# Key and group-0 value projections as 512-column units accumulated over two contraction halves in five PSUM banks

A Trainium2 kernel in raw Bass, reviewed for correctness before it was run.

## The reference

~~~python
import math
import jax
import jax.numpy as jnp
from jax import lax
import numpy as np
D_MODEL = 1024
BATCH = 1
SEQ = 512
DEPTH = 1
DEC_BATCH = 8
DEC_SEQ = 8
PAST_LEN = 2048
PAGE_SIZE = 128
A_GROUPS = ((128, 1), (512, 4), (2048, 16))
A_HEADS = 4
A_HEAD_DIM = 128
A_QKV = len(A_GROUPS) * A_HEADS * A_HEAD_DIM
A_OUT = A_HEADS * A_HEAD_DIM
Q_BLOCK = 128
R_HEADS = 4
R_KEY_DIM = 128
R_VAL_DIM = 256
R_QK = R_HEADS * R_KEY_DIM
R_V = R_HEADS * R_VAL_DIM
R_CHUNK = 128
ROPE_BASE = 10000.0
EPS = 1e-5
NEG_INF = -1e30
DEEPNORM_ALPHA = (2 * DEPTH) ** 0.25
DEEPNORM_BETA = (8 * DEPTH) ** -0.25
SPLIT_SIZES = (A_QKV, A_QKV, A_QKV, A_OUT, R_QK, R_QK, R_V, R_V, D_MODEL, D_MODEL)
D_IN = sum(SPLIT_SIZES)
SPLIT_POINTS = tuple(int(s) for s in np.cumsum(SPLIT_SIZES)[:-1])
kernel_name = 'dilated_retention_hybrid_step'
def alibi_slopes(n):
    return jnp.exp2(-8.0 * jnp.arange(1, n + 1, dtype=jnp.float32) / n)
def rotary(x, pos):
    half = x.shape[-1] // 2
    inv = 1.0 / (ROPE_BASE ** jnp.linspace(0.0, 1.0, half, dtype=jnp.float32))
    ang = pos.astype(jnp.float32)[:, None] * inv[None, :]
    cos = jnp.cos(ang)[None, :, None, :]
    sin = jnp.sin(ang)[None, :, None, :]
    x1, x2 = x[..., :half], x[..., half:]
    return jnp.concatenate([x1 * cos - x2 * sin, x1 * sin + x2 * cos], axis=-1)
def dilated_mixture_attention(q, ext_k, ext_v, buf_lens):
    B, T, G, H, dh = q.shape
    qb = Q_BLOCK if T % Q_BLOCK == 0 else T
    n_blk = T // qb
    slopes = alibi_slopes(G * H).reshape(G, H)
    scale = dh ** -0.5
    def block(bi):
        t0 = bi * qb
        qblk = lax.dynamic_slice_in_dim(q, t0, qb, axis=1).astype(jnp.float32)
        lses, outs = [], []
        for g, (w, d) in enumerate(A_GROUPS):
            nk = w // d + 1
            dist = jnp.arange(nk, dtype=jnp.int32) * d
            idx = buf_lens[g] + t0 + jnp.arange(qb, dtype=jnp.int32)[:, None] - dist[None, :]
            valid = idx >= 0
            idx = jnp.maximum(idx, 0)
            kg = jnp.take(ext_k[g], idx, axis=1).astype(jnp.float32)
            vg = jnp.take(ext_v[g], idx, axis=1).astype(jnp.float32)
            s = (jnp.einsum('bqhd,bqkhd->bhqk', qblk[:, :, g], kg) * scale
                 - slopes[g][None, :, None, None] * dist.astype(jnp.float32)[None, None, None, :])
            s = jnp.where(valid[None, None], s, NEG_INF)
            lse = jax.nn.logsumexp(s, axis=-1)
            p = jnp.exp(s - lse[..., None])
            outs.append(jnp.einsum('bhqk,bqkhd->bqhd', p, vg))
            lses.append(lse)
        wts = jax.nn.softmax(jnp.stack(lses, axis=0), axis=0)
        return jnp.einsum('gbhq,gbqhd->bqhd', wts, jnp.stack(outs, axis=0))
    o = lax.map(block, jnp.arange(n_blk, dtype=jnp.int32))
    return o.transpose(1, 0, 2, 3, 4).reshape(B, T, H, dh)
def retention_chunkwise(q, k, v, s0):
    B, T, H, dk = q.shape
    dv = v.shape[-1]
    c = R_CHUNK if T % R_CHUNK == 0 else T
    n = T // c
    lg = jnp.log1p(-jnp.exp2(-5.0 - jnp.arange(H, dtype=jnp.float32)))
    i = jnp.arange(c, dtype=jnp.float32)
    diff = i[:, None] - i[None, :]
    causal = diff >= 0
    dmat = jnp.where(causal[None], jnp.exp(jnp.where(causal, diff, 0.0)[None] * lg[:, None, None]), 0.0)
    q_decay = jnp.exp((i[:, None] + 1.0) * lg[None, :])
    k_decay = jnp.exp((c - 1.0 - i)[:, None] * lg[None, :])
    chunk_decay = jnp.exp(c * lg)
    def to_chunks(a):
        return a.reshape(B, n, c, H, a.shape[-1]).transpose(1, 0, 2, 3, 4)
    def step(S, qkv):
        qc, kc, vc = qkv
        att = jnp.einsum('bihd,bjhd->bhij', qc, kc) * dmat[None]
        o = (jnp.einsum('bhij,bjhe->bihe', att, vc)
             + jnp.einsum('bihd,bhde->bihe', qc, S) * q_decay[None, :, :, None])
        S = (chunk_decay[None, :, None, None] * S
             + jnp.einsum('bjhd,bjhe->bhde', kc * k_decay[None, :, :, None], vc))
        return S, o
    S, o = lax.scan(step, s0, (to_chunks(q), to_chunks(k), to_chunks(v)))
    return o.transpose(1, 0, 2, 3, 4).reshape(B, T, H, dv), S
def hybrid_layer(x, pos0, bufs, s0, w_in, w_pa, w_pb, w_o, gn_g, ln_g, ln_b):
    B, T, _ = x.shape
    G = len(A_GROUPS)
    h = x @ w_in
    qa, ka, va, za, qr, kr, vr, zr, ga, gb = jnp.split(h, SPLIT_POINTS, axis=-1)
    qa = qa.reshape(B, T, G, A_HEADS, A_HEAD_DIM)
    ka = ka.reshape(B, T, G, A_HEADS, A_HEAD_DIM)
    va = va.reshape(B, T, G, A_HEADS, A_HEAD_DIM)
    ext_k, ext_v, lens, new_bufs = [], [], [], []
    for g, (w, d) in enumerate(A_GROUPS):
        kv_new = jnp.stack([ka[:, :, g], va[:, :, g]], axis=2)
        if bufs is None:
            kv_all = kv_new
            lens.append(0)
        else:
            kv_all = jnp.concatenate([bufs[g].astype(kv_new.dtype), kv_new], axis=1)
            lens.append(bufs[g].shape[1])
        ext_k.append(kv_all[:, :, 0])
        ext_v.append(kv_all[:, :, 1])
        keep = min(w, kv_all.shape[1])
        new_bufs.append(kv_all[:, kv_all.shape[1] - keep:])
    o_a = dilated_mixture_attention(qa, ext_k, ext_v, lens)
    pos = pos0 + jnp.arange(T, dtype=jnp.int32)
    qr = rotary(qr.reshape(B, T, R_HEADS, R_KEY_DIM).astype(jnp.float32), pos)
    kr = rotary(kr.reshape(B, T, R_HEADS, R_KEY_DIM).astype(jnp.float32), pos) * (R_KEY_DIM ** -0.5)
    vr = vr.reshape(B, T, R_HEADS, R_VAL_DIM).astype(jnp.float32)
    o_r, s_new = retention_chunkwise(qr, kr, vr, s0.astype(jnp.float32))
    mu = jnp.mean(o_r, axis=-1, keepdims=True)
    var = jnp.mean(jnp.square(o_r - mu), axis=-1, keepdims=True)
    o_r = ((o_r - mu) * lax.rsqrt(var + EPS)).reshape(B, T, R_V) * gn_g.astype(jnp.float32)
    y_a = (jax.nn.silu(za) * o_a.reshape(B, T, A_OUT).astype(x.dtype)) @ w_pa
    y_b = (jax.nn.silu(zr) * o_r.astype(x.dtype)) @ w_pb
    out = (jax.nn.sigmoid(ga) * y_a + jax.nn.sigmoid(gb) * y_b) @ w_o
    z = (DEEPNORM_ALPHA * x + out).astype(jnp.float32)
    zm = jnp.mean(z, axis=-1, keepdims=True)
    zv = jnp.mean(jnp.square(z - zm), axis=-1, keepdims=True)
    y = ((z - zm) * lax.rsqrt(zv + EPS) * ln_g.astype(jnp.float32) + ln_b.astype(jnp.float32)).astype(x.dtype)
    return y, new_bufs[0], new_bufs[1], new_bufs[2], s_new.astype(x.dtype)
def setup_inputs(seed: int = 0) -> dict:
    key = jax.random.key(seed)
    ks = jax.random.split(key, 16)
    f32 = jnp.float32
    x_prompt = jax.random.normal(ks[0], (BATCH, SEQ, D_MODEL), f32)
    x_sample = jax.random.normal(ks[1], (DEC_BATCH, DEC_SEQ, D_MODEL), f32)
    caches = [jax.random.normal(ks[2 + g], (DEC_BATCH, min(w, PAST_LEN), 2, A_HEADS, A_HEAD_DIM), f32)
              for g, (w, _) in enumerate(A_GROUPS)]
    state_ret = 0.5 * jax.random.normal(ks[5], (DEC_BATCH, R_HEADS, R_KEY_DIM, R_VAL_DIM), f32)
    offs = np.concatenate([[0], np.cumsum(SPLIT_SIZES)])
    col_scale = np.ones((D_IN,), np.float32)
    col_scale[offs[2]:offs[3]] = DEEPNORM_BETA
    col_scale[offs[6]:offs[7]] = DEEPNORM_BETA
    w_in = jax.random.normal(ks[6], (D_MODEL, D_IN), f32) * (D_MODEL ** -0.5) * jnp.asarray(col_scale)
    w_pa = jax.random.normal(ks[7], (A_OUT, D_MODEL), f32) * (A_OUT ** -0.5) * DEEPNORM_BETA
    w_pb = jax.random.normal(ks[8], (R_V, D_MODEL), f32) * (R_V ** -0.5) * DEEPNORM_BETA
    w_o = jax.random.normal(ks[9], (D_MODEL, D_MODEL), f32) * (D_MODEL ** -0.5) * DEEPNORM_BETA
    gn_g = 1.0 + 0.02 * jax.random.normal(ks[10], (R_V,), f32)
    ln_g = 1.0 + 0.02 * jax.random.normal(ks[11], (D_MODEL,), f32)
    ln_b = 0.02 * jax.random.normal(ks[12], (D_MODEL,), f32)
    return {'x_prompt': x_prompt, 'x_sample': x_sample,
            'cache_kv_w128': caches[0], 'cache_kv_w512': caches[1], 'cache_kv_w2048': caches[2],
            'state_ret': state_ret,
            'w_in': w_in, 'w_pa': w_pa, 'w_pb': w_pb, 'w_o': w_o,
            'gn_g': gn_g, 'ln_g': ln_g, 'ln_b': ln_b}
def reference(x_prompt, x_sample, cache_kv_w128, cache_kv_w512, cache_kv_w2048, state_ret,
              w_in, w_pa, w_pb, w_o, gn_g, ln_g, ln_b):
    y_p, x_p = x_prompt, x_prompt
    y_s, x_s = x_sample, x_sample
    for layer in range(DEPTH):
        s0_p = jnp.zeros((x_p.shape[0], R_HEADS, R_KEY_DIM, R_VAL_DIM), jnp.float32)
        y_p, kv128_p, kv512_p, kv2048_p, ret_p = hybrid_layer(
            x_p, 0, None, s0_p, w_in, w_pa, w_pb, w_o, gn_g, ln_g, ln_b)
        y_s, kv128_s, kv512_s, kv2048_s, ret_s = hybrid_layer(
            x_s, PAST_LEN, (cache_kv_w128, cache_kv_w512, cache_kv_w2048), state_ret,
            w_in, w_pa, w_pb, w_o, gn_g, ln_g, ln_b)
        x_p, x_s = y_p, y_s
    return (y_p, y_s, kv128_p, kv512_p, kv2048_p, ret_p, kv128_s, kv512_s, kv2048_s, ret_s)
_drawn_inputs = setup_inputs
def setup_inputs(seed=0):
    import zlib
    import numpy as np
    out = dict(_drawn_inputs(seed))
    spreads = {}
    factors = {}
    for name, (base, spread) in spreads.items():
        noise = np.random.default_rng([zlib.crc32(name.encode()), seed]).standard_normal(out[name].shape)
        drawn = base * np.exp(spread * noise) if base else spread * noise
        out[name] = jnp.asarray(drawn.astype(out[name].dtype))
    for name, factor in factors.items():
        out[name] = (out[name] * factor).astype(out[name].dtype)
    return out
~~~

## The kernel before

This version passed the check below.

Parts that the change does not touch are left out, as marked.

~~~python
import math
from contextlib import ExitStack
import numpy as np
import concourse.bass as bass
from concourse import mybir
F32 = mybir.dt.float32
F32R = mybir.dt.float32r
ALU = mybir.AluOpType
ACT = mybir.ActivationFunctionType
AX = mybir.AxisListType
P = 128
D_MODEL, D_IN = 1024, 10240
KT_N = D_MODEL // P
SEQ, DEC_B, DEC_T = 512, 8, 8
NS = DEC_B * DEC_T
NTOK = NS + SEQ
QBLK = SEQ // P
TT = QBLK + 1
HALF = NTOK // 2
NPAIR = NS + NTOK
GROUPS = ((128, 1), (512, 4), (2048, 16))
G, H, DH = 3, 4, 128
RH, RK, RV = 4, 128, 256
A_QKV, A_OUT = G * H * DH, H * DH
OFF_Q, OFF_K, OFF_V = 0, A_QKV, 2 * A_QKV
OFF_ZA = 3 * A_QKV
OFF_QR = OFF_ZA + A_OUT
OFF_KR = OFF_QR + RH * RK
OFF_VR = OFF_KR + RH * RK
OFF_ZR = OFF_VR + RH * RV
OFF_GA = OFF_ZR + RH * RV
OFF_GB = OFF_GA + D_MODEL
SCALE = DH ** -0.5
EPS = 1e-5
ALPHA = 2 ** 0.25
PAST = 2048
MASKED = -1e32
CW = 256
HW = KT_N * CW // 2
A_CH, B_CH, C_CH = 6, 2, 2
UD, TD = 5, 6
# ... lines 42 to 44 left out
ZR_UNIT = 23
A_UNITS = 27
B_UNITS = 10
A_TG, B_TG = 12, 10
U_B = H * A_UNITS
TG_B = TD + H * A_TG
TB_B = H * A_TG // 2
A_COPY_B = 5
D_COPY_B = A_COPY_B - 2
QUAD = P // H
TURNED = H * DEC_T
KTILES, TILES = 5, 13
KEYT = 3
VTILES = TILES + 1
OWN = G * DEC_T
OWN_AT, FAR_AT = 2 * P, 2 * P + OWN
COLS = FAR_AT + P
Q_VARIANTS = G + 4
SLOTS = ((0, 5), (5, 9), (9, 13))
KEY_BANK = (2, 3, 0, 2, 3)
FAR_Q = DEC_T // 2
FAR_PIECE = 8
FAR_PIECES = 64 // FAR_PIECE
ND_W = (384, 384, 256, 256)
ND_O = (0, 384, 768, 1024)
BLOCKS = ((2, 1, 1), (2, 1, 1), (3, 2, 2), (3, 2, 2))
PROB_GROUP = (4, 5, 6, 8)
_W = [("ident", P), ("slopes", 12), ("cos", TT * 64), ("sin", TT * 64), ("dmats", RH * NS), ("bias", COLS), ("kdec", RH * TT),
# ... lines 73 to 77 left out
NCONST = _o
NHEAD = 2 * P
# ... lines 80 to 129 left out
    put("kdec", kd)
    put("cdec", np.broadcast_to(np.stack([np.exp(P * lg), np.exp(DEC_T * lg)], 1), (P, RH, 2)))
    put("bmask", (i[:NS, None] // DEC_T == np.arange(DEC_B)[None]).astype(np.float32))
    nd = np.zeros((P, sum(ND_W)), np.float32)
    for n in range(4):
        w, d = GROUPS[max(0, n - 1)]
        j = np.arange(ND_W[n])
        if n < 2:
            dist = 2 * i[:, None] + n + P - j[None, :]
        else:
            dist = 2 * (i[:, None] + P - j[None, :])
        ok = (dist >= 0) & (dist <= w) & (dist % d == 0)
        nd[:, ND_O[n]:ND_O[n] + ND_W[n]] = np.where(ok, -dist, MASKED)
    return c, nd
WARM = 16
EARLY = 2
STATE_AT = (0, 4, 2, 6)
EARLY_GATES = 2
OUT_UNITS = ([(n, t) for n in range(2) for t in range(TT)]
             + [(2, 0), (2, 1), (3, 0), (2, 4), (3, 1), (2, 2), (3, 4), (3, 2), (2, 3), (3, 3)])
FINISHED = [t for n, t in OUT_UNITS if n == 3]
X_ORDER = [(0, 1), (1, 2), (None, 0), (2, 3), (3, 4), (4, 5), (5, 6), (6, 7), (7, 2)]
def unit_bank(u):
    return (u + (u >= ZR_UNIT)) % 2
class Links:
    def __init__(self, eng, sem):
        self.eng, self.sem, self.base, self.n, self.turn, self.per = eng, sem, 0, 0, None, 0
    def enter(self, turn, per):
        self.base, self.turn, self.per, self.n = self.base + self.n, turn, per, 0
    def leave(self, turns):
        assert self.n == self.per, f"links per turn: {self.n}, not {self.per}"
        self.base, self.turn, self.n = self.base + turns * self.per, None, 0
    def after(self, ins):
        ins.then_inc(self.sem, 1)
        self.n += 1
        v = self.base + self.n
        self.eng.wait_ge(self.sem, v if self.turn is None else self.turn * self.per + v)
def bass_hybrid_step(nc, x_prompt, x_sample, cache128, cache512, cache2048, state_ret, w_in, w_pa, w_pb, w_o,
# ... lines 168 to 172 left out
    with ExitStack() as ctx:
        def sb(name, shape, dt=F32, scope=ctx):
            return scope.enter_context(nc.sbuf_tensor(name, shape, dt))
        def sem(name):
            return ctx.enter_context(nc.semaphore(name))
        bank = [ctx.enter_context(nc.psum_tensor(f"bank{b}", [P, 512], F32)) for b in range(8)]
# ... lines 179 to 189 left out
        sb("pad_u", [P, 8])
        def const(name, parts=P):
            o, w = COL[name]
            return con[0:parts, o:o + w]
# ... lines 194 to 221 left out
        fscr = nc.dram_tensor("fscr", (H, DEC_T, 2 * DEC_B, 64), F32, kind="Internal").ap()
# ... lines 223 to 331 left out
        CREDIT = [(w_low, 2), (unit_done, 5), (unit_free, 3), (gate_free, 2), (tg_done, 6), (score_free, 1),
# ... lines 333 to 339 left out
        def _(sp):
            def load_half(c, s, pieces):
                sp.wait_ge(w_low, c * 2 + s + 1)
                settle(sp)
                for dst, src in pieces:
                    sp.dma_start(dst, src).then_inc(w_in_s[s], 16 * (2 // len(pieces)))
            def columns(c, offs, width, which=(0, 1)):
                for s in which:
                    dst = wraw[s].rearrange("p (k n) -> p k n", n=CW)
                    src = w_in.rearrange("(k p) n -> p k n", p=P)[:, 4 * s:4 * s + 4, :]
                    if width == CW:
                        pieces = [(dst, src[:, :, bass.ds(offs[0], CW)])]
                    else:
                        pieces = [(dst[:, :, n * width:(n + 1) * width], src[:, :, bass.ds(offs[n], width)])
                                  for n in range(2)]
                    load_half(c, s, pieces)
            half_x = D_MODEL // 2
            for s in range(2):
                if s == 0:
                    sp.dma_start(con[:, 0:P], consts[:, 0:P]).then_inc(ident_in, 16)
                sp.dma_start(xn[:, 0:QBLK, s * half_x:(s + 1) * half_x],
                             x_prompt[0].rearrange("(t p) d -> p t d", p=P)[:, :, s * half_x:(s + 1) * half_x])\
                    .then_inc(x_in[s], 16)
                if s == 0:
                    sp.dma_start(xn[0:NS, QBLK, :], x_sample.rearrange("b t d -> (b t) d")).then_inc(x_in[2], 16)
                    sp.wait_ge(credits, 1)
                columns(0, (OFF_K, OFF_K + 512), DH, (s,))
            def rows(g, b, lo, n):
                w = GROUPS[g][0]
                src = caches[g][b].rearrange("s c h d -> s (c h d)")[DEC_T:w]
                dst = kv_s[g][b].rearrange("s c h d -> s (c h d)")[0:w - DEC_T]
                sp.dma_start(dst[bass.ds(lo, n), :], src[bass.ds(lo, n), :]).then_inc(copied, 16)
            def far_keys(h, half):
                if half == 0:
                    sp.wait_ge(far_summed, h * FAR_PIECES + FAR_PIECES)
                    settle(sp)
                src = caches[2].rearrange("b (n m q) c h e -> q (b n) m c (h e)", q=16, n=2)
                for q in range(half * FAR_Q, (half + 1) * FAR_Q):
                    sp.dma_start(far[q:P:DEC_T, :, :], src[q, :, :, 0, bass.ds(h * DH, DH)])\
                        .then_inc(far_in, 16)
            def stage_a(h, last, first=False):
                cols = [(OFF_K + 1024, OFF_V), (OFF_Q, OFF_Q + 512), (OFF_Q + 1024, OFF_ZA), (OFF_V + 512, OFF_V + 1024)]
                for j, (a, b) in enumerate(cols):
                    columns(h * A_CH + (j + 1), (h * DH + a, h * DH + b), DH)
                    if j == 0 and first:
                        sp.dma_start(con[:, P:NCONST], consts[:, P:NCONST]).then_inc(con_in, 16)
                    elif j == 0:
                        rows(2, 0, h * 510, 510)
                    elif j < 3:
                        far_keys(h, j - 1)
                    else:
                        rows(2, 1, h * 510, 510)
                columns(h * A_CH + 5, (h * RV + OFF_ZR,), CW)
                rows(2, 2, h * 510, 510)
                if first:
                    rows(2, 0, 0, 510)
                if last:
                    columns(C0_B, (OFF_QR, OFF_KR), RK)
                else:
                    columns(h * A_CH + 6, (h * DH + (DH + OFF_K), h * DH + (DH + OFF_K + 512)), DH)
                for b in range(D_COPY_B, A_COPY_B - 1):
                    rows(2, b, h * 510, 510)
                for b in range(A_COPY_B - 1):
                    rows(1, b, h * 126, 126)
                    rows(0, b, h * 30, 30)
            stage_a(0, False, True)
            with sp.Fori(1, H - 1) as h:
                stage_a(h, False)
            stage_a(H - 1, True)
            sp.dma_start(gn[:, :], gn_t).then_inc(gn_in, 16)
            def head_constants(r):
                sp.dma_start(hcon[:, :], consts[:, bass.ds(NCONST + r * NHEAD, NHEAD)]).then_inc(hcon_in, 16)
            head_constants(0)
            def far_scores(r):
                src = fscr.rearrange("h q x m -> h q (x m)")
                for h in range(H):
                    sp.dma_start(fars[h * QUAD:h * QUAD + DEC_T, :], src[h, :, bass.ds(r * (2 * P), 2 * P)])\
                        .then_inc(far_back, 16)
            def retention_chunk(c, r, which):
                if which == 0:
                    columns(c, (r * RK + OFF_QR, r * RK + OFF_KR), RK)
                else:
                    columns(c, (r * RV + OFF_VR,), CW)
            views = [caches[g].rearrange("b (m d) c h e -> b m d c (h e)", d=GROUPS[g][1]) for g in range(G)]
            def load_tiles(b, which, slot):
                def pick(g, lo, k):
                    return views[g][bass.ds(b, 1), :, lo:lo + k, which, :].rearrange("b m d e -> m (b d) e")
                if slot == 0:
                    dst, landed = (keyslot, key_in) if which == 0 else (cslot[slot], slot_in[slot])
                    sp.dma_start(dst[:, 0:1, :], pick(0, 0, 1)).then_inc(landed, 16)
                    sp.dma_start(dst[:, 1:5, :], pick(1, 0, 4)).then_inc(landed, 16)
                else:
                    sp.dma_start(cslot[slot][:, 0:4, :], pick(2, SLOTS[slot][0] - 5, 4)).then_inc(slot_in[slot], 32)
# ... lines 433 to 532 left out
        def _(pool):
# ... lines 534 to 537 left out
            pool.sem_inc(credits, 1)
            pool.wait_ge(xl_done, KT_N + 1)
            pool.dma_start(nd[:, :], dist_tab).then_inc(nd_in, 16)
            def store_kv(h, which):
                done = k_stored if which == 0 else v_stored
                for g in range(G):
# ... lines 544 to 554 left out
                    src = ks[:, g * DH:(g + 1) * DH] if which == 0 else vn[:, g * DH:(g + 1) * DH]
                    pool.dma_start(dst, src).then_inc(done, 16)
            with pool.Fori(0, H) as h:
                pool.wait_ge(unit_free, h * A_UNITS + (3 + 10))
                store_kv(h, 0)
                pool.wait_ge(far_row, h + 1)
                for m in range(0, 64, FAR_PIECE):
# ... lines 562 to 564 left out
                    tt(a, a, qrow[:, :].rearrange("p (a e) -> p a e", a=1).to_broadcast([P, FAR_PIECE, DH]),
                       ALU.mult).then_inc(far_prod, 1)
                pool.wait_ge(unit_free, h * A_UNITS + (3 + 23))
                store_kv(h, 1)
                pool.wait_ge(k_stored, h * 96 + 96)
# ... lines 570 to 590 left out
            def rotation(r):
                pool.wait_ge(unit_free, r * B_UNITS + (3 + U_B + 5))
                settle(pool)
                tt(y1, x1, cs, ALU.mult)
# ... lines 595 to 597 left out
                own.after(tt(tm, x2, cs, ALU.mult))
                tt(y2, y2, tm, ALU.add).then_inc(rot_done, 1)
                pool.wait_ge(rot_done, r + 1)
                kdec = const("kdec")[:, bass.ds(r * TT, TT)].rearrange("p (t a) -> p t a", a=1).to_broadcast([P, TT, RK])
                tt(kd[:, :, :], rot[:, :, RK:2 * RK], kdec, ALU.mult).then_inc(kd_done, 1)
            def retention_head(r, last):
# ... lines 604 to 607 left out
                for n in range(4):
# ... lines 609 to 611 left out
                    dst = ret_s[at:at + 2, bass.ds(r, 1), :, :].rearrange("b r d e -> d (b r) e")
                    pool.dma_start(dst, st[:, at:at + 2, :]).then_inc(st_stored, 16)
                pool.wait_ge(rt_free[1], r * 9 + 7)
                settle(pool)
# ... lines 616 to 644 left out
        def _(pe):
            def turn(out, in_):
                k = in_.shape[0]
                return pe.transpose(out, in_, ident[0:k, 0:k])
            def mm3(out, lhs, rhs, n, first=0, end=None):
                for k in range(first, n if end is None else end):
                    pe.matmul(out, lhs[0](k), rhs[0](k), start=(k == 0), stop=False)
                    pe.matmul(out, lhs[0](k), rhs[1](k), start=False, stop=False)
                    last = pe.matmul(out, lhs[1](k), rhs[0](k), start=False, stop=(k == n - 1))
                return last
            def tok(t):
                return slice(NS + t * P, NS + (t + 1) * P)
            def chunk_ready(c):
                pe.wait_ge(w_low, c * 2 + 4)
            def weights(par, lo, n, width=CW):
                return [(lambda k, a=a: a[par][:, k * width + lo:k * width + lo + n]) for a in (wh, wl)]
            def halves(hi, lo, s):
                return [(lambda k, a=a: a[:, k, s * HALF:(s + 1) * HALF]) for a in (hi, lo)]
            xh_all = xh[:, :, NS:NPAIR]
            def tiles(hi, lo, t):
                return [(lambda k, a=a: a[:, k, tok(t)]) for a in (hi, lo)]
            def rows_of(out, pair, lo, t, par, first=0, end=KT_N):
                w = weights(par, 0, CW)
                if t < QBLK:
# ... lines 669 to 673 left out
                return last
            def natural(par, free, t, b):
                pe.wait_ge(unit_free, free)
                rows_of(bank[b][:, 0:CW], xh, xl, t, par).then_inc(unit_done, 1)
            def transposed(par, free, n, s, b):
                pe.wait_ge(unit_free, free)
                mm3(bank[b][:, 0:HALF], weights(par, n * P, P), halves(xh_all, xl, s), KT_N).then_inc(unit_done, 1)
            pe.wait_ge(ident_in, 16)
            for n in range(WARM):
                turn(bank[7][:, 0:P], ident)
            for k, b in X_ORDER:
                if k in (0, KT_N // 2):
                    pe.wait_ge(x_in[k // (KT_N // 2)], 16)
                if k is None:
                    pe.wait_ge(x_in[2], 16)
                    for n in range(KT_N):
                        last = turn(bank[b][:, n * NS:(n + 1) * NS], xn[0:NS, QBLK, n * P:(n + 1) * P])
                else:
                    if k == KT_N - 1:
                        pe.wait_ge(xh_done, 2)
                        pe.wait_ge(xl_done, 2)
                    for t in range(QBLK):
                        last = turn(bank[b][:, t * P:(t + 1) * P], xn[:, t, k * P:(k + 1) * P])
                last.then_inc(xt_done, 1)
            pe.wait_ge(xh_done, KT_N // 2 + 1)
            pe.wait_ge(xl_done, KT_N // 2 + 1)
            pe.wait_ge(w_low, 3)
            for t in range(EARLY):
                rows_of(bank[t][:, 0:CW], xh, xl, t, 0, 0, KT_N // 2)
            pe.wait_ge(xh_done, KT_N + 1)
            pe.wait_ge(xl_done, KT_N + 1)
            chunk_ready(0)
            for t in range(EARLY):
                rows_of(bank[t][:, 0:CW], xh, xl, t, 0, KT_N // 2).then_inc(unit_done, 1)
            def attention_head(h, begun=0):
                def unit(u):
                    return h * A_UNITS + (u + 3 if u == ZR_UNIT else u + 2)
                def group_free(n):
                    pe.wait_ge(tg_free[n % 2], h * (A_TG // 2) + (n // 2 + 1))
                    return bank[6 + n % 2]
                def group_read(n):
                    pe.wait_ge(tg_free[n % 2], h * (A_TG // 2) + (n // 2 + 2))
                def key_blocks(bi):
                    half, a = bi // 2, bi % 2
                    return [(0, k + half) for k in range(2 + half)] + [(g, 2 * a + j) for g in (1, 2) for j in range(half + 1)]
                def group_of(bi):
                    return PROB_GROUP[bi]
                def scores(bi):
                    pe.wait_ge(score_free, h * QBLK + (bi + 1))
                    half, a = bi // 2, bi % 2
                    q = 2 * a * P + half * P
                    for g in range(G):
# ... lines 726 to 729 left out
                    last.then_inc(score_done, 1)
                def probs_by_key(bi, lo=0, hi=12):
                    if lo == 0:
                        pe.wait_ge(exp_done, h * QBLK + (bi + 1))
# ... lines 734 to 738 left out
                        last = turn(b[:, (x % 4) * P:(x % 4 + 1) * P], sp_[bi % 2][:, x * P:(x + 1) * P])
                        if x % 4 == 3 or x == nb - 1:
                            last.then_inc(tg_done, 1)
                def output(bi):
                    pe.wait_ge(o_read, h * QBLK + (bi + 1))
                    if bi == 0:
                        pe.wait_ge(far_row, h + 1)
                        settle(pe)
                    blocks = key_blocks(bi)
                    for x, (g, k) in enumerate(blocks):
                        if x % 4 == 0:
                            group_read(group_of(bi) + x // 4)
                        last = pe.matmul(bank[2][:, 0:P], pt[bi % 2][:, x * P:(x + 1) * P],
                                         kv[:, k, (G + g) * DH:(G + g + 1) * DH], start=(x == 0), stop=(x == len(blocks) - 1))
                    last.then_inc(o_done, 1)
                for j in range(2):
                    chunk_ready(h * A_CH + j)
                    for t in range(0 if j else begun, TT):
                        natural(j % 2, unit(5 * j + t), t, unit_bank(5 * j + t))
                def query_unit(u):
                    transposed(0, unit(u), (u - 10) // 2, u % 2, unit_bank(u))
                def q2_za_unit(u):
                    transposed(1, unit(u), (u - 14) // 2, u % 2, unit_bank(u))
                def value_unit(u):
                    t, b = u - 18, unit_bank(u)
                    if t == QBLK:
                        natural(0, unit(u), t, b)
                        return
                    pe.wait_ge(unit_free, unit(u))
                    lo = NS + t // 2 + 2 * P * (t % 2)
                    x = [(lambda k, a=a: a[:, k, lo:lo + 2 * P - 1:2]) for a in (xh_all, xl)]
                    mm3(bank[b][:, 0:CW], x, weights(0, 0, CW), KT_N).then_inc(unit_done, 1)
                def zr_unit(u):
                    transposed(1, unit(u), (u - ZR_UNIT) // 2, (u - ZR_UNIT) % 2, unit_bank(u))
                chunk_ready(h * A_CH + 2)
                query_unit(10)
                pe.wait_ge(unit_free, h * A_UNITS + (3 + 10))
                for g in range(2):
                    b = group_free(g)
# ... lines 778 to 792 left out
                for u in (14, 15, 16):
                    q2_za_unit(u)
                    if u == 15:
                        pe.wait_ge(unit_free, h * A_UNITS + (3 + 15))
                        pe.wait_ge(o_read, h * QBLK + 1)
                        turn(bank[2][:, P:2 * P], qdup[:, :]).then_inc(far_turned, 1)
                group_read(2)
                group_read(3)
                pe.wait_ge(unit_free, h * A_UNITS + (3 + 16))
                scores(0)
                q2_za_unit(17)
# ... lines 804 to 815 left out
                zr_unit(23)
                pe.wait_ge(unit_free, h * A_UNITS + (3 + 23))
                output(0)
                probs_by_key(2)
                output(1)
                zr_unit(24)
                probs_by_key(3)
                output(2)
                zr_unit(25)
                output(3)
                zr_unit(26)
                for n in range(2):
                    pe.wait_ge(o_read, h * QBLK + (2 * n + 3))
                    b = group_free(10 + n)
                    for x in range(2):
                        last = turn(b[:, x * P:(x + 1) * P], on[:, 2 * n + x, :])
                    last.then_inc(tg_done, 1)
            attention_head(0, EARLY)
            with pe.Fori(1, H) as h:
                attention_head(h)
            def qk_unit(n, r, u):
                natural(0, r * B_UNITS + (n + U_B + u + 2), u, u % 2)
            chunk_ready(C0_B)
            qk_unit(0, 0, 0)
            for b in range(2):
                pe.wait_ge(tg_free[b], TB_B + 1)
            pe.matmul(bank[7][:, 0:1], ident, ident[:, 0:1], start=True, stop=True).then_inc(a_end, 1)
            for u in range(1, TT):
                qk_unit(0, 0, u)
            def transpose_tile(r, x, j):
                if j == 0:
                    pe.wait_ge(key_in, r * 64 + (32 * x + 32))
                    settle(pe)
                if j == 2:
                    pe.wait_ge(unit_free, r * B_UNITS + (3 + U_B + 5 + 4 * x))
                if j > 2:
                    pe.wait_ge(key_copied, r * (2 * KTILES) + (KTILES * x + j - 2))
# ... lines 853 to 857 left out
            def retention_head(r, last_head):
# ... lines 859 to 929 left out
                def sample_att():
                    b = group(2)
                    settle(pe)
                    pe.matmul(b[0:NS, 0:NS], qkts[:, NS:2 * NS], qkts[:, 0:NS], start=True, stop=True).then_inc(rt_done, 1)
                def sample_output():
                    pe.wait_ge(km_done, r + 1)
                    pe.wait_ge(unit_free, r * B_UNITS + (3 + U_B + 6))
                    pe.wait_ge(st_in, r * 16 + 16)
                    b = group(4)
# ... lines 939 to 961 left out
                def state_group(n):
                    if n == 0:
                        pe.wait_ge(kd_done, r + 2)
                        pe.wait_ge(unit_free, r * B_UNITS + (3 + U_B + 10))
                    b = group(10 + n)
                    for t in range(2):
# ... lines 968 to 1095 left out
        def _(act):
# ... lines 1097 to 1223 left out
            act.wait_ge(kd_done, 1)
            high(C0_B + 1, 1, lambda: act.wait_ge(unit_done, UD + U_B))
            act.wait_ge(cleared, 1)
            queries(0, 0)
# ... lines 1228 to 1237 left out
            act.wait_ge(split_l, 3)
            def feature_tile(f, first=False):
                if not first:
                    high(f * C_CH + (C0_C + 1), 1, lambda: act.wait_ge(br_done, f * 4 + 1), 6 * P)
                act.wait_ge(u_done, f + 1)
                for u in range(4):
                    act.wait_ge(gt_done, f * 4 + (u + 1))
                    act.activation(sgc[:, u // 2, (u % 2) * HALF:(u % 2 + 1) * HALF], bank[u][:, 0:HALF], ACT.Sigmoid)\
                        .then_inc(gt_free, 1)
                high(f * C_CH + (C0_C + 2), 0, lambda: act.wait_ge(gt_done, f * 4 + 4))
                act.wait_ge(u_done, f + 2)
                act.activation(uh[:, bass.ds(f, 1), NS:NPAIR].rearrange("p k n -> p (k n)"), uc[:, 0, :], ACT.Copy)\
                    .then_inc(uh_done, 1)
            feature_tile(0, True)
            with act.Fori(1, KT_N) as f:
                feature_tile(f)
            high(C0_O + 1, 1, lambda: act.wait_ge(br_done, 1 + 4 * KT_N))
            high(C0_O + 2, 0, lambda: act.wait_ge(ou_done, TT))
            high(C0_O + 3, 1, lambda: act.wait_ge(ou_done, 2 * TT))
            for x, t in enumerate(FINISHED):
                m = P if t < QBLK else NS
                act.wait_ge(y_done, x + 1)
                dst = y_prompt[0, t * P:(t + 1) * P, :] if t < QBLK else y_sample.rearrange("b t d -> (b t) d")
                act.dma_start(dst, z[0:m, t, :]).then_inc(y_stored, 16)
            act.wait_ge(y_stored, 16 * TT)
        @block.vector
        def _(dve):
            own = Links(dve, dve_l)
            tt = dve.tensor_tensor
            def low(c, par, n=HW, halves=(0, 1)):
                for s in halves:
                    dve.wait_ge(w_high, c * 2 + (s + 1))
# ... lines 1270 to 1272 left out
            for n, (k, b) in enumerate(X_ORDER):
                dve.wait_ge(xh_done, n + 1)
                if k is None:
                    for out in (xl, xh):
                        i = tt(out[:, :, 0:NS], bank[b][:, :].rearrange("p (k n) -> p k n", n=NS),
                               xh[:, :, NS:P].bitcast(F32), ALU.subtract)
                    i.then_inc(xl_done, 1)
                else:
                    tt(xl[:, k, NS:NTOK], bank[b][:, :], xh[:, k, P:NPAIR].bitcast(F32), ALU.subtract).then_inc(xl_done, 1)
                if k == KT_N // 2 - 1:
                    low(0, 0, halves=(0,))
            low(0, 0, halves=(1,))
            def attention_head(h):
                def unit(u):
                    dve.wait_ge(unit_done, h * A_UNITS + (UD + u + 1))
                    return bank[unit_bank(u)]
                def group(n):
                    dve.wait_ge(tg_done, h * A_TG + (TD + n + 1))
                    return bank[6 + n % 2]
                def queries(u, g, s):
# ... lines 1293 to 1301 left out
                    if s == 0:
                        dve.tensor_scalar(q[:, 0:j, :], b[:, NS:HALF].rearrange("p (j a) -> p j a", a=2), SCALE, None,
                                          ALU.mult).then_inc(unit_free, 1)
                    else:
                        dve.tensor_scalar(q[:, j:2 * P, :], b[:, 0:HALF].rearrange("p (j a) -> p j a", a=2), SCALE, None,
                                          ALU.mult).then_inc(unit_free, 1)
                def silu(u, n, out):
                    b = unit(u)
                    dve.wait_ge(gate_sig, h * 6 + (n + 1))
                    tt(out, b[:, 0:HALF], sg[:, n % 2, :], ALU.mult).then_inc(unit_free, 1)
                    dve.wait_ge(unit_free, h * A_UNITS + (3 + u + 1))
                    dve.sem_inc(gate_free, 1)
                def keys_values(u, t, lo):
                    b = unit(u)
                    if t < QBLK:
                        dve.tensor_copy(kv[:, t, lo:lo + CW], b[:, 0:CW]).then_inc(unit_free, 1)
                        return
                    nk = max(0, min(CW, G * DH - lo))
# ... lines 1320 to 1327 left out
                    for out, a, e in parts:
                        i = tt(out, b[NS:P, a:e], out, ALU.add)
                    i.then_inc(unit_free, 1)
                def softmax(bi):
                    if bi == 0:
# ... lines 1333 to 1337 left out
                    for g in range(G):
# ... lines 1339 to 1345 left out
                        o += n
                    i.then_inc(score_free, 1)
                    dve.wait_ge(score_free, h * QBLK + (bi + 2))
                    dve.tensor_reduce(nmax[:, bi:bi + 1], sp_[bi % 2][:, 0:o], AX.X, ALU.max, negate=True)\
                        .then_inc(max_done, 1)
                def probs(bi, n):
                    x = (n - PROB_GROUP[bi]) * 4
                    w = min(4, sum(BLOCKS[bi]) - x) * P
                    b = group(n)
                    dve.tensor_copy(pt[bi % 2][:, x * P:x * P + w], b[:, 0:w]).then_inc(tg_free[n % 2], 1)
                def output(bi):
                    dve.wait_ge(exp_done, h * QBLK + (bi + 1))
                    own.after(dve.reciprocal(rinv[:, bi:bi + 1], rsum[:, bi:bi + 1]))
                    dve.wait_ge(o_done, h * QBLK + (bi + 1))
                    dve.tensor_scalar(on[:, bi, :], bank[2][:, 0:P], rinv[:, bi:bi + 1], None, ALU.mult)\
                        .then_inc(o_read, 1)
                c = h * A_CH
                dve.wait_ge(kv_out, h + 1)
                for j in range(2):
                    for t in range(TT):
                        if t == 2:
                            low(c + (j + 1), (j + 1) % 2)
                        keys_values(5 * j + t, t, CW * j)
                queries(10, 0, 0)
                b = group(1)
                dve.tensor_copy(kt[:, 1, :].rearrange("p (a j) -> p j a", a=2), b[:, :].rearrange("p (j a) -> p j a", a=2))\
                    .then_inc(tg_free[1], 1)
                low(c + 3, 1)
                for u in range(1, 4):
                    queries(10 + u, u // 2, u % 2)
                b = group(3)
                dve.tensor_copy(ktn[:, bass.ds(h * (G * NS), G * NS)], b[:, 0:G * NS]).then_inc(tg_free[1], 1)
                queries(14, 2, 0)
                low(c + 4, 0)
                queries(15, 2, 1)
                def za(n):
                    silu(16 + n, n, oa[:, bass.ds(h * NTOK + n * HALF, HALF)])
                def zr(n):
# ... lines 1384 to 1386 left out
                def far_sum(n):
# ... lines 1388 to 1391 left out
                    dve.tensor_reduce(fsum[:, n * FAR_PIECE:(n + 1) * FAR_PIECE],
                                      far[:, n * FAR_PIECE:(n + 1) * FAR_PIECE, :], AX.X, ALU.add).then_inc(far_summed, 1)
                za(0)
                softmax(0)
# ... lines 1396 to 1415 left out
                zr(1)
                probs(3, 9)
                output(2)
                far_sum(4)
                far_sum(5)
                zr(2)
                output(3)
                far_sum(6)
                far_sum(7)
                zr(3)
                for n in range(2):
                    b = group(10 + n)
                    o = oa[:, bass.ds(h * NTOK + (NS + 2 * n * P), 2 * P)].rearrange("p (j a) -> p j a", a=2)
                    tt(o, b[:, 0:2 * P].rearrange("p (a j) -> p j a", a=2), o, ALU.mult).then_inc(tg_free[n % 2], 1)
            with dve.Fori(0, H) as h:
                own.enter(h, 7)
                attention_head(h)
            own.leave(H)
            dve.wait_ge(tg_free[1], TB_B + 1)
            dve.sem_inc(a_end, 1)
            dve.wait_ge(a_end, 4)
            dve.wait_ge(gn_in, 16)
            dve.memset(qm[:, :], 0.0)
            dve.memset(bank[4][:, :], 0.0)
            dve.memset(pm[:, :], 0.0).then_inc(cleared, 1)
            def projected(n, r, t):
                dve.wait_ge(unit_done, r * B_UNITS + (n + UD + U_B + t + 1))
                b = bank[t % 2]
                if t < QBLK:
                    dve.tensor_copy(qk[:, t, :], b[:, 0:2 * RK]).then_inc(unit_free, 1)
                    return
                own.after(dve.tensor_copy(qk[0:NS, t, :], b[0:NS, 0:2 * RK]))
                tt(qk[0:NS, t, :], b[NS:P, 0:2 * RK], qk[0:NS, t, :], ALU.add).then_inc(unit_free, 1)
            projected(0, 0, 0)
            low(C0_B + 1, 1)
# ... lines 1451 to 1453 left out
            def retention_head(r, last):
# ... lines 1455 to 1460 left out
                def rows(x):
# ... lines 1462 to 1467 left out
                    own.after(tt(srow[:, FAR_AT:COLS], fars[:, x * P:(x + 1) * P], const("bias")[:, FAR_AT:COLS], ALU.add))
                    dve.tensor_reduce(smx[:, 0:1], srow[:, :], AX.X, ALU.max, negate=True).then_inc(rows_max, 1)
                def probs(x):
                    dve.wait_ge(cp_done, r * 2 + (x + 1))
# ... lines 1472 to 1487 left out
                def values(n, ahead=0):
                    dve.wait_ge(unit_done, r * B_UNITS + (UD + U_B + 5 + n + ahead + 1))
                    b = bank[(5 + n) % 2]
                    t = (QBLK, 0, 1, 2, 3)[n]
                    if t < QBLK:
                        dve.tensor_copy(vr[:, t, :], b[:, 0:RV]).then_inc(unit_free, 1)
                        return
                    own.after(dve.tensor_copy(vr[0:NS, t, :], b[0:NS, 0:RV]))
                    tt(vr[0:NS, t, :], b[NS:P, 0:RV], vr[0:NS, t, :], ALU.add).then_inc(unit_free, 1)
                def sample_states(n):
                    b = group(5 + n)
                    s = st[:, STATE_AT[n]:STATE_AT[n] + 2, :]
                    dve.scalar_tensor_tensor(out=s, in0=s, scalar=const("cdec")[:, bass.ds(r * 2 + 1, 1)],
                                             in1=b[:, :].rearrange("p (b e) -> p b e", e=RV), op0=ALU.mult,
                                             op1=ALU.add).then_inc(rt_free[(5 + n) % 2], 1)
                def statistics():
                    dve.wait_ge(rt_free[0], r * 9 + 8)
# ... lines 1505 to 1691 left out
_INS = ["x_prompt", "x_sample", "cache_kv_w128", "cache_kv_w512", "cache_kv_w2048", "state_ret", "w_in", "w_pa",
        "w_pb", "w_o", "gn_g", "ln_g", "ln_b"]
_OUTS = ([(1, SEQ, D_MODEL), (DEC_B, DEC_T, D_MODEL)] + [(1, min(w, SEQ), 2, H, DH) for w, _ in GROUPS]
         + [(1, RH, RK, RV)] + [(DEC_B, w, 2, H, DH) for w, _ in GROUPS] + [(DEC_B, RH, RK, RV)])
def kernel(**inputs):
# ... lines 1697 to 1705 left out
    args = [nc.dram_tensor(name, a.shape, _mybir.dt.from_np(a.dtype), kind="ExternalInput").ap()
            for name, a in arrays.items()]
    for i, shape in enumerate(_OUTS):
        args.append(nc.dram_tensor(f"out_{i}_dram", shape, F32, kind="ExternalOutput").ap())
# ... lines 1710 to 1713 left out
~~~

## The change

For each head, the three key groups and the first value group are now projected together as one 512-column product per token tile, replacing two 256-column passes. The two weight chunks of that stage each carry half of the contraction for all 512 columns. Five banks therefore hold open sums while the second chunk is split into high and low parts. Stationary operands are reused over twice the columns, evacuation halves to one wide copy per tile, and head 0 can start all five tiles as soon as the first quarter of the contraction has arrived.

~~~diff
--- before.py
+++ after.py
@@ -141,9 +141,11 @@
         ok = (dist >= 0) & (dist <= w) & (dist % d == 0)
         nd[:, ND_O[n]:ND_O[n] + ND_W[n]] = np.where(ok, -dist, MASKED)
     return c, nd
 WARM = 16
-EARLY = 2
+WIDE_T = (0, 1, QBLK, 2, 3)
+WIDE_BANK = (3, 4, 5, 0, 1)
+KQ = KT_N // 4
 STATE_AT = (0, 4, 2, 6)
 EARLY_GATES = 2
 OUT_UNITS = ([(n, t) for n in range(2) for t in range(TT)]
              + [(2, 0), (2, 1), (3, 0), (2, 4), (3, 1), (2, 2), (3, 4), (3, 2), (2, 3), (3, 3)])
@@ -352,8 +354,18 @@
                     else:
                         pieces = [(dst[:, :, n * width:(n + 1) * width], src[:, :, bass.ds(offs[n], width)])
                                   for n in range(2)]
                     load_half(c, s, pieces)
+            def key_columns(c, h, part, which=(0, 1)):
+                for s in which:
+                    dst = wraw[s].rearrange("p (k n) -> p k n", n=2 * CW)
+                    rows_in = w_in.rearrange("(k p) n -> p k n", p=P)
+                    pieces = []
+                    for k in range(KQ):
+                        row = rows_in[:, (part * 2 + s) * KQ + k, OFF_K:OFF_K + (G + 1) * A_OUT]
+                        row = row.rearrange("p (g n) -> p g n", n=A_OUT)
+                        pieces.append((dst[:, k, :].rearrange("p (g n) -> p g n", n=DH), row[:, :, bass.ds(h * DH, DH)]))
+                    load_half(c, s, pieces)
             half_x = D_MODEL // 2
             for s in range(2):
                 if s == 0:
                     sp.dma_start(con[:, 0:P], consts[:, 0:P]).then_inc(ident_in, 16)
@@ -362,9 +374,9 @@
                     .then_inc(x_in[s], 16)
                 if s == 0:
                     sp.dma_start(xn[0:NS, QBLK, :], x_sample.rearrange("b t d -> (b t) d")).then_inc(x_in[2], 16)
                     sp.wait_ge(credits, 1)
-                columns(0, (OFF_K, OFF_K + 512), DH, (s,))
+                key_columns(0, 0, 0, (s,))
             def rows(g, b, lo, n):
                 w = GROUPS[g][0]
                 src = caches[g][b].rearrange("s c h d -> s (c h d)")[DEC_T:w]
                 dst = kv_s[g][b].rearrange("s c h d -> s (c h d)")[0:w - DEC_T]
@@ -377,11 +389,14 @@
                 for q in range(half * FAR_Q, (half + 1) * FAR_Q):
                     sp.dma_start(far[q:P:DEC_T, :, :], src[q, :, :, 0, bass.ds(h * DH, DH)])\
                         .then_inc(far_in, 16)
             def stage_a(h, last, first=False):
-                cols = [(OFF_K + 1024, OFF_V), (OFF_Q, OFF_Q + 512), (OFF_Q + 1024, OFF_ZA), (OFF_V + 512, OFF_V + 1024)]
-                for j, (a, b) in enumerate(cols):
-                    columns(h * A_CH + (j + 1), (h * DH + a, h * DH + b), DH)
+                cols = [None, (OFF_Q, OFF_Q + 512), (OFF_Q + 1024, OFF_ZA), (OFF_V + 512, OFF_V + 1024)]
+                for j, offs in enumerate(cols):
+                    if j == 0:
+                        key_columns(h * A_CH + 1, h, 1)
+                    else:
+                        columns(h * A_CH + (j + 1), (h * DH + offs[0], h * DH + offs[1]), DH)
                     if j == 0 and first:
                         sp.dma_start(con[:, P:NCONST], consts[:, P:NCONST]).then_inc(con_in, 16)
                     elif j == 0:
                         rows(2, 0, h * 510, 510)
@@ -395,9 +410,9 @@
                     rows(2, 0, 0, 510)
                 if last:
                     columns(C0_B, (OFF_QR, OFF_KR), RK)
                 else:
-                    columns(h * A_CH + 6, (h * DH + (DH + OFF_K), h * DH + (DH + OFF_K + 512)), DH)
+                    key_columns(h * A_CH + 6, h + 1, 0)
                 for b in range(D_COPY_B, A_COPY_B - 1):
                     rows(2, b, h * 510, 510)
                 for b in range(A_COPY_B - 1):
                     rows(1, b, h * 126, 126)
@@ -697,18 +712,35 @@
                 last.then_inc(xt_done, 1)
             pe.wait_ge(xh_done, KT_N // 2 + 1)
             pe.wait_ge(xl_done, KT_N // 2 + 1)
             pe.wait_ge(w_low, 3)
-            for t in range(EARLY):
-                rows_of(bank[t][:, 0:CW], xh, xl, t, 0, 0, KT_N // 2)
+            def key_unit(i, part, first=0, end=KT_N // 2):
+                t, out = WIDE_T[i], bank[WIDE_BANK[i]]
+                w = [a[part] for a in (wh, wl)]
+                for n in range(first, end):
+                    k = part * (KT_N // 2) + n
+                    high, low = (a[:, n * 2 * CW:(n + 1) * 2 * CW] for a in w)
+                    if t == QBLK:
+                        pe.matmul(out[:, :], xh[:, k, 0:P], high, start=(k == 0), stop=False)
+                        last = pe.matmul(out[:, :], xh[:, k, 0:P], low, start=False, stop=(k == KT_N - 1))
+                    else:
+                        pe.matmul(out[:, :], xh_all[:, k, tok(t)], high, start=(k == 0), stop=False)
+                        pe.matmul(out[:, :], xh_all[:, k, tok(t)], low, start=False, stop=False)
+                        last = pe.matmul(out[:, :], xl[:, k, tok(t)], high, start=False, stop=(k == KT_N - 1))
+                return last
+            for i in range(TT):
+                if i == 2:
+                    pe.wait_ge(xh_done, KT_N // 2 + 2)
+                    pe.wait_ge(xl_done, KT_N // 2 + 2)
+                key_unit(i, 0, 0, KQ)
+            chunk_ready(0)
+            for i in range(TT):
+                key_unit(i, 0, KQ).then_inc(unit_done, 1)
             pe.wait_ge(xh_done, KT_N + 1)
             pe.wait_ge(xl_done, KT_N + 1)
-            chunk_ready(0)
-            for t in range(EARLY):
-                rows_of(bank[t][:, 0:CW], xh, xl, t, 0, KT_N // 2).then_inc(unit_done, 1)
-            def attention_head(h, begun=0):
+            def attention_head(h, first=False):
                 def unit(u):
-                    return h * A_UNITS + (u + 3 if u == ZR_UNIT else u + 2)
+                    return h * A_UNITS + (u + 3 if u == ZR_UNIT else u + 1 if u == 10 else u + 2)
                 def group_free(n):
                     pe.wait_ge(tg_free[n % 2], h * (A_TG // 2) + (n // 2 + 1))
                     return bank[6 + n % 2]
                 def group_read(n):
@@ -750,12 +782,18 @@
                             group_read(group_of(bi) + x // 4)
                         last = pe.matmul(bank[2][:, 0:P], pt[bi % 2][:, x * P:(x + 1) * P],
                                          kv[:, k, (G + g) * DH:(G + g + 1) * DH], start=(x == 0), stop=(x == len(blocks) - 1))
                     last.then_inc(o_done, 1)
-                for j in range(2):
-                    chunk_ready(h * A_CH + j)
-                    for t in range(0 if j else begun, TT):
-                        natural(j % 2, unit(5 * j + t), t, unit_bank(5 * j + t))
+                if not first:
+                    chunk_ready(h * A_CH)
+                    pe.wait_ge(score_free, h * QBLK + 1)
+                    for i in range(TT):
+                        if i > 2:
+                            pe.wait_ge(unit_free, h * A_UNITS + (i - 1))
+                        key_unit(i, 0).then_inc(unit_done, 1)
+                chunk_ready(h * A_CH + 1)
+                for i in range(TT):
+                    key_unit(i, 1).then_inc(unit_done, 1)
                 def query_unit(u):
                     transposed(0, unit(u), (u - 10) // 2, u % 2, unit_bank(u))
                 def q2_za_unit(u):
                     transposed(1, unit(u), (u - 14) // 2, u % 2, unit_bank(u))
@@ -829,9 +867,9 @@
                     b = group_free(10 + n)
                     for x in range(2):
                         last = turn(b[:, x * P:(x + 1) * P], on[:, 2 * n + x, :])
                     last.then_inc(tg_done, 1)
-            attention_head(0, EARLY)
+            attention_head(0, True)
             with pe.Fori(1, H) as h:
                 attention_head(h)
             def qk_unit(n, r, u):
                 natural(0, r * B_UNITS + (n + U_B + u + 2), u, u % 2)
@@ -1360,13 +1398,24 @@
                     dve.tensor_scalar(on[:, bi, :], bank[2][:, 0:P], rinv[:, bi:bi + 1], None, ALU.mult)\
                         .then_inc(o_read, 1)
                 c = h * A_CH
                 dve.wait_ge(kv_out, h + 1)
-                for j in range(2):
-                    for t in range(TT):
-                        if t == 2:
-                            low(c + (j + 1), (j + 1) % 2)
-                        keys_values(5 * j + t, t, CW * j)
+                low(c + 1, 1)
+                for i, t in enumerate(WIDE_T):
+                    if i == 2:
+                        low(c + 2, 0)
+                    dve.wait_ge(unit_done, h * A_UNITS + (UD + TT + i + 1))
+                    b = bank[WIDE_BANK[i]]
+                    if t < QBLK:
+                        dve.tensor_copy(kv[:, t, 0:2 * CW], b[:, :]).then_inc(unit_free, 2)
+                        continue
+                    parts = ((ks[:, :], 0, G * DH), (vn[:, 0:DH], G * DH, 2 * CW))
+                    for out, lo, hi in parts:
+                        last = dve.tensor_copy(out, b[0:NS, lo:hi])
+                    own.after(last)
+                    for out, lo, hi in parts:
+                        last = tt(out, b[NS:P, lo:hi], out, ALU.add)
+                    last.then_inc(unit_free, 2)
                 queries(10, 0, 0)
                 b = group(1)
                 dve.tensor_copy(kt[:, 1, :].rearrange("p (a j) -> p j a", a=2), b[:, :].rearrange("p (j a) -> p j a", a=2))\
                     .then_inc(tg_free[1], 1)
@@ -1427,9 +1476,9 @@
                     b = group(10 + n)
                     o = oa[:, bass.ds(h * NTOK + (NS + 2 * n * P), 2 * P)].rearrange("p (j a) -> p j a", a=2)
                     tt(o, b[:, 0:2 * P].rearrange("p (a j) -> p j a", a=2), o, ALU.mult).then_inc(tg_free[n % 2], 1)
             with dve.Fori(0, H) as h:
-                own.enter(h, 7)
+                own.enter(h, 6)
                 attention_head(h)
             own.leave(H)
             dve.wait_ge(tg_free[1], TB_B + 1)
             dve.sem_inc(a_end, 1)
~~~

## The check

The check is the build for the chip, then a run in the instruction-level simulator with its race detector on. The run must end, and the outputs must be finite and agree with the reference within bounds. The ways it can end:

A. it passes
B. a data race: two accesses to the same memory (SBUF, PSUM or DRAM) that nothing orders, a PSUM bank conflict among them
C. a semaphore race: a wait that different increments can meet, or an increment or clear that is not ordered with a wait and can change what the wait sees
D. deadlock or hang: instructions wait on each other for ever, whether the build finds the cycle, the simulator stops, or the run times out
E. NaN or inf turns up in an output or on the way
F. wrong values: finite, but they differ from the reference by more than the check allows
G. a read of memory that was never written or still holds another tile's data, or an access out of bounds
H. the build refuses the kernel: no space, an operand or instruction that the hardware rules do not allow, or a check of the builder such as low-precision accumulation
I. the chip stops the program with an error

## The review, before the run

**Weight layout.** `key_columns` fills `wraw[s]` viewed as two rows of 512, with contraction tile `(part * 2 + s) * KQ + k`.
- Part 0 holds tiles 0,1 and 2,3. Part 1 holds 4,5 and 6,7.
- `key_unit` reads `n * 2 * CW` with `k = part * 4 + n`, which is the same map.
- The source window starts at `OFF_K` and spans four blocks of 512, so the columns are K0, K1, K2, V0, matching the old `kv[:, t, 0:512]`.
- Two pieces per half add 16 each, so `w_in_s` still gains 32.
- The largest offset is 3*128+128 = 512, in bounds.

**Banks at head 0.** The units write banks 3, 4, 5, 0, 1, which held x transposes.
- `xh_done` and `xl_done` at 5 cover `X_ORDER` items 0 to 4, that is banks 1, 2, 0, 3, 4 and tiles k = 0..3 plus the samples.
- Bank 5 is item 5. It is guarded by the wait for 6 at `i == 2`.
- `w_low >= 3` gives half 0 (k = 0,1). `chunk_ready(0)` gives k = 2,3. The wait for 9 precedes part 1.

**Banks at heads 1 to 3.** Banks 3 to 5 appear to be the score banks.
- `score_free >= 4h+1`, with credit 1, means every earlier score read is done.
- Bank 0 was last used by unit 25. The wait at i=3 is 27h+2 = 3 + 27(h-1) + 26, which is exact.
- Bank 1 was last used by unit 26. The wait at i=4 is 27h+3, also exact.
- `scores(0)` follows a wait for `3 + 16`, so the wide copies have left banks 3 to 5.

**Accumulation.** Each sum owns a whole bank, `start` is set only at k=0, and nothing else is issued into those banks between the parts. The Trainium skill's PSUM page limits one matmul output to a bank of 512 fp32 and clears written bits per bank. Five open groups in five banks satisfy both rules.

**unit_done.** Each part adds 5, so a head still adds 27. Chunk c is consumed at 5 and chunk c+1 at 10, as before, so untouched ACT waits based on consumption should keep their meaning. DVE waits for `UD + TT + i + 1`, which is the part 1 increment of unit i.

**unit_free.** Five increments of 2 give 5, 7, 9, 11, 13.
- Unit 10 (bank 0) waits for 11, which is i=3 freed.
- Unit 11 (bank 1) waits for 13, which is i=4 freed.
- Pool and PE waits at `3 + 10` still mean that all keys are copied.
- A left-out wait between 4 and 12 would change meaning. None is visible.

**Deadlock.** Apart from the wait for 9 at head 0, part 1 waits only for `chunk_ready(c+1)`.
- DVE runs `low(c + 1, 1)` before any copy of the head.
- `low(c + 2, 0)` at i=2 needs ACT's split of c+2. That should need five part 0 increments plus a load released by `low(c+1)`.
- PE issues all of part 1 without waiting for a free, so no cycle closes.

**Reuse of wl[1].** `low(c+1)` now precedes any unit wait of its own head. The previous head's `zr(3)` already waited for unit 26, the last reader of that buffer.

**Links.** The old count of 7 fits three sample-tile additions plus four reciprocals. One sample-tile addition is gone, so `enter(h, 6)` agrees with the assertion.

**Sample tile.** `xh[:, k, 0:P]` holds low rows, then high rows. The two row halves are copied and added into `ks` and `vn`. The adds wait on the later copy, which follows the earlier one on the same engine. `kv_out` still precedes these writes. Buffer widths are left out, but the old slices imply 384 for `ks`.

**Numerics.** The same products are summed in fp32, in the same k order.

**Least trusted place.** `.then_inc(unit_free, 2)` on a compute instruction deserves the least trust. The Trainium skill's overview says compute semaphores step by 1. Nothing shown proves a step of 2 is refused, and the arithmetic is consistent if it is accepted. Second are the hidden ACT waits before the splits of chunks c+1 and c+2.

A 82%, B 4%, C 3%, D 3%, E 0.5%, F 2%, G 1%, H 4%, I 0.5%.
Forecast: A.

## The result

The version passed the check. It also gave the right result on a Trainium2 chip.

## Why

The run shows that the version builds, passes the race detector, agrees with the reference and is right on a chip. What follows reads from the code why the risky places hold. None of the slips named was run.

**Five open sums.** `key_unit` writes whole banks `(3, 4, 5, 0, 1)`, with `start=(k == 0)` only in part 0 and `stop` only at the last tile of part 1. PE issues nothing into those banks between the parts. Two groups open on the same partitions of one bank, each with its own `start`, would be unsafe, because the first matmul of one clears the written bits of the other (the PSUM page that the review cites).

**Taking over banks.** At head 0 the counts at 5 cover the first five items of `X_ORDER`, whose banks are 1, 2, 0, 3, 4. Bank 5 is the sixth item, and the wait for `KT_N // 2 + 2` at `i == 2` covers it. At later heads `pe.wait_ge(score_free, h * QBLK + 1)` waits for every earlier score read. For banks 0 and 1, `h * A_UNITS + (i - 1)` gives 27h+2 and 27h+3. With the credit of 3, these mean that units 25 and 26 of the head before are freed, the last users of those banks. Without the wait at `i == 2` at head 0, or the one for 27h+3 at later heads, PE would write a bank that DVE may still read.

**Giving banks back.** Each wide copy adds 2, so `unit_free` goes 27h+5, 7, 9, 11, 13. Unit 10 writes bank 0 and waits for 27h+11, when `i = 3` is copied. Unit 11 writes bank 1 and waits for 27h+13, when `i = 4` is copied. A wait of 27h+9 for unit 10 would let it overwrite bank 0 before its copy. The old value of 27h+12 would be safe but would pass only at 13. `scores(0)` stands behind a wait for `3 + 16`, so banks 3 to 5 are copied out by then.

**Totals.** Part 0 and part 1 add 5 each to `unit_done`, and units 10 to 26 add 17, so a head still adds 27. Later waits in terms of `A_UNITS` keep their meaning.

**Place of the split.** DVE calls `low(c + 1, 1)` before its first wait for a finished tile. PE stands at `chunk_ready(h * A_CH + 1)` before any part 1 matmul, so it needs that call. Had the call stayed after the first two copies, as in the old loop, DVE would stand at the `unit_done` wait of its first tile. PE, earlier in its own order, would stand at `chunk_ready`. DVE would wait for PE's part 1, and PE for the split that DVE had not reached: a deadlock.

**Weight buffers.** `low(c + 1, 1)` overwrites `wl[1]` after the previous head's `zr(3)` has waited for unit 26, its last reader. `low(c + 2, 0)` at `i == 2` overwrites `wl[0]`. DVE has by then waited for unit `i = 1` of part 1, and PE issued all of part 0 before that.

**Layout.** `key_columns` loads tile `(part * 2 + s) * KQ + k`, and `key_unit` uses `part * 4 + n` at column `n * 512`. The two agree. `own.enter(h, 6)` matches one sample-tile link fewer, and the assertion in `leave` would have refused a stale 7.

**A step of 2.** `.then_inc(unit_free, 2)` on a DVE copy was accepted by the build, the simulator and the chip.

**Not settled.** The ACT waits for chunks c+1 and c+2, the bank choice inside `scores` and the buffer widths are left out. The pass shows that they fit, not how. No time is shown either.

## On a chip

A simulator pass leaves open what the chip's timing does, for example with the sample-tile add that reads `ks` behind a wait on the later `vn` copy alone. The Trainium skill's VectorE page reports stale reads between unsynchronised neighbouring Vector instructions. The chip gave the right result for this version; how many runs that was is not shown.

## The review in hindsight

The forecast was right. What decided it was counting `unit_free` in steps of 2 ("5, 7, 9, 11, 13") against the waits of units 10 and 11, and matching each of the five banks to its last user. The placing of `low(c + 1, 1)` ahead of any copy was also read correctly as what keeps PE and DVE from waiting on each other.

There is one real gap. The paragraph on buffer reuse closes `wl[1]` only. The new place of `low(c + 2, 0)` overwrites `wl[0]`, and the review treats that call only as a deadlock question, with "should need five part 0 increments". The printed code closes the race: at `i == 2` DVE has already waited for `h * A_UNITS + UD + TT + 2`, which PE can post only after all of that head's part 0.

The least trusted place, the step of 2, proved acceptable. The 4% for a refusal by the build was a fair reserve, since no line shown decided it beforehand.

## What to carry to other kernels

When work is regrouped so that several sums stay open across two weight chunks, list for each bank its last user before and its next user after, and check both waits with numbers, credits included. When the step of a semaphore changes, recompute every wait on it: one between the new values passes later, one that lands on a new value may now stand for another tile, and later waits rest on the total staying the same. Check too that the engine preparing the second chunk does so before it waits for a result that needs that chunk.
